# A change to a kernel

A Trainium2 kernel in Tile. Each change is traced through the code before it is run; then its result is given, and at the end why.

## The inputs

From the reference program:

~~~python
D_MODEL = 1024
BATCH = 1
SEQ = 512
DEPTH = 2
HEAD_DIM = 64
MIX_WIDTH = D_MODEL
ATT_Q_HEADS = (MIX_WIDTH // 2) // HEAD_DIM
ATT_KV_HEADS = 2
ATT_GROUP = ATT_Q_HEADS // ATT_KV_HEADS
ATT_WIDTH = ATT_Q_HEADS * HEAD_DIM
ATT_KV_WIDTH = ATT_KV_HEADS * HEAD_DIM
WINDOW = 128
BLOCK = 128
RWKV_HEADS = (MIX_WIDTH // 4) // HEAD_DIM
RWKV_WIDTH = RWKV_HEADS * HEAD_DIM
DECAY_LORA = 64
ICLR_LORA = 64
GATE_LORA = 128
RWKV_GN_EPS = 64e-5
CONV_WIDTH = MIX_WIDTH - ATT_WIDTH - RWKV_WIDTH
CONV_K = 3
ATT_PROJ_WIDTH = ATT_WIDTH + 2 * ATT_KV_WIDTH
RWKV_SIZES = (RWKV_WIDTH, RWKV_WIDTH, RWKV_WIDTH, DECAY_LORA, ICLR_LORA, GATE_LORA)
RWKV_PROJ_WIDTH = 3 * RWKV_WIDTH + DECAY_LORA + ICLR_LORA + GATE_LORA
CONV_PROJ_WIDTH = 3 * CONV_WIDTH
PROJ_WIDTH = ATT_PROJ_WIDTH + RWKV_PROJ_WIDTH + CONV_PROJ_WIDTH
D_FF = 2816
N_MOD = 9
EPS = 1e-6
kernel_name = "hymba_style_hybrid_swa_rwkv7_shortconv_macaron_adaln"
_drawn_inputs = setup_inputs
def setup_inputs(seed: int = 0) -> dict:
    key = jax.random.key(seed)
    ks = iter(jax.random.split(key, 32))
    nrm = lambda shape, s: jax.random.normal(next(ks), shape, jnp.float32) * s
    L, D = DEPTH, D_MODEL
    return {
        'x': nrm((BATCH, SEQ, D), 1.0),
        'c': nrm((BATCH, D), 1.0),
        'w_ada': nrm((L, D, N_MOD * D), 0.1 * D ** -0.5),
        'b_ada': nrm((L, N_MOD * D), 0.01),
        'g_ffn1': 1.0 + nrm((L, D), 0.05),
        'w_ffn1_in': nrm((L, D, 2 * D_FF), D ** -0.5),
        'w_ffn1_out': nrm((L, D_FF, D), D_FF ** -0.5),
        'g_mix': 1.0 + nrm((L, D), 0.05),
        'w_mix_in': nrm((L, D, PROJ_WIDTH), D ** -0.5),
        'w_mix_out': nrm((L, MIX_WIDTH, D), MIX_WIDTH ** -0.5),
        'att_q_gain': 1.0 + nrm((L, HEAD_DIM), 0.05),
        'att_k_gain': 1.0 + nrm((L, HEAD_DIM), 0.05),
        'att_sinks': nrm((L, ATT_Q_HEADS), 1.0),
        'rwkv_mu': jax.random.uniform(next(ks), (L, RWKV_PROJ_WIDTH), jnp.float32),
        'rwkv_w0': jax.random.uniform(next(ks), (L, RWKV_WIDTH), jnp.float32, -6.0, -1.0),
        'rwkv_w_w2': nrm((L, DECAY_LORA, RWKV_WIDTH), 0.1 * DECAY_LORA ** -0.5),
        'rwkv_a0': nrm((L, RWKV_WIDTH), 0.1),
        'rwkv_a_w2': nrm((L, ICLR_LORA, RWKV_WIDTH), 0.1 * ICLR_LORA ** -0.5),
        'rwkv_g_w2': nrm((L, GATE_LORA, RWKV_WIDTH), GATE_LORA ** -0.5),
        'rwkv_k_k': 1.0 + nrm((L, RWKV_WIDTH), 0.1),
        'rwkv_k_a': 1.0 + nrm((L, RWKV_WIDTH), 0.1),
        'rwkv_r_k': nrm((L, RWKV_HEADS, HEAD_DIM), 0.1),
        'rwkv_gn_w': 1.0 + nrm((L, RWKV_WIDTH), 0.05),
        'rwkv_gn_b': nrm((L, RWKV_WIDTH), 0.01),
        'conv_w': nrm((L, CONV_K, CONV_WIDTH), CONV_K ** -0.5),
        'g_ffn2': 1.0 + nrm((L, D), 0.05),
        'w_ffn2_in': nrm((L, D, 2 * D_FF), D ** -0.5),
        'w_ffn2_out': nrm((L, D_FF, D), D_FF ** -0.5),
    }
def setup_inputs(seed=0):
    import zlib
    import numpy as np
    out = dict(_drawn_inputs(seed))
    spreads = {}
    factors = {'att_q_gain': 6.777,
     'att_k_gain': 7.327,
     'att_sinks': 12.419,
     'rwkv_w_w2': 8.0,
     'rwkv_a0': 3.526,
     'rwkv_a_w2': 3.645,
     'rwkv_gn_w': 3.338,
     'rwkv_gn_b': 8.0}
    for name, (base, spread) in spreads.items():
        noise = np.random.default_rng([zlib.crc32(name.encode()), seed]).standard_normal(out[name].shape)
        drawn = base * np.exp(spread * noise) if base else spread * noise
        out[name] = __import__('jax').numpy.asarray(drawn.astype(out[name].dtype))
    for name, factor in factors.items():
        out[name] = (out[name] * factor).astype(out[name].dtype)
    return out
~~~

## The kernel

This version passes the check below. Parts that the changes do not touch are left out, as marked.

~~~python
import math
from contextlib import ExitStack, contextmanager, nullcontext
import concourse.bass as bass
import concourse.tile as tile
from concourse import mybir
from concourse._compat import with_exitstack
F32 = mybir.dt.float32
F32R = mybir.dt.float32r
I32 = mybir.dt.int32
AF = mybir.ActivationFunctionType
ALU = mybir.AluOpType
AXL = mybir.AxisListType
ORDER = mybir.DependencyInfo(mybir.DependencyClass.Sync, mybir.DependencyReason.DATA)
P = 128
D = 1024
T = 512
L = 2
KD = D // P
FF = 2816
NF = FF // P
EPS = 1e-6
GN_EPS = 64e-5
NB = T // P
CH = 64
NC = T // CH
HB = math.exp(-0.5) / 2
BASE = 16
QE = False
TILES = ("key", "value", "q0", "q1", "q2", "q3", "lo", "k0", "r0", "v0", "c0", "u0", "o0", "k1", "r1", "v1", "gate", "c1", "u1", "o1")
STEPS = ("c0","w1","S00","x0","w1","C00","x1","c1","w1",4,"q0","q1",4,"q2","q3","D01","x2","x3","T0",4,"q4","q5","D02","x4","x5",4,"q6","q7",2,"T1",2,"u","D03","v","x6","x7","D11",2,"r","S10",1,"a0","a1","C10",1,"n0","n1","a2","l0","a3","l1","n2","n3",2,"S12","a4","l2","a5","l3",2,"C12","S13","n4","n5","a6","l4","a7","l5",2,"C13","n6","n7",1,"l6","l7",1)
PAD = 26
GAP = 448
GROUPS = ((0, 12), (12, 22))
DOTS = {
    (0, 0): {1: (0, 1, 2, 3, 4, 5, 6, 7), 2: (0, 1, 2, 3, 0), 3: (1, 2, 3), 4: (0, 1, 2, 3, 1), 5: (4, 5, 6, 7), 6: (4, 5, 6, 7), 7: (4, 5, 6, 7), 8: (5, 6, 7, 5), 9: (6, 7, 6), 10: (7, 7)},
    (0, 6): {2: (0, 1, 2, 3), 3: (4, 5, 6, 7), 4: (2, 3, 4, 5), 5: (6, 7, 2, 3), 6: (5, 6, 7, 4), 7: (5, 6, 7, 4), 8: (5, 6, 7, 5), 9: (6, 7, 6), 10: (7, 7)},
    (1, 6): {2: (0, 1), 3: (4, 5), 4: (2, 3), 5: (6, 7)},
}
DOTS[1, 0] = DOTS[0, 6]
MIX_DOTS = ("q1", "q2", "q3", "lo", "k0", "r0")
RWKV_WORK, ATT_WORK, FILL_WORK = 29.8, 15.2, 129.6
def _columns(spec):
    cols, n = {}, 0
    for name, w in spec:
        cols[name] = (n, n + w)
        n += w
    return cols, n
PAR, NPAR = _columns((
# ... lines 49 to 52 left out
CON, NCON = _columns((
# ... lines 54 to 57 left out
def trunk_kernel(ctx, tc, ins, out, layers=L, phases=("ffn1", "mix", "ffn2")):
    nc = tc.nc
    PSUM = bass.MemoryType.PSUM
    const = ctx.enter_context(tc.tile_pool(name="const", bufs=1))
    small_ = ctx.enter_context(tc.tile_pool(name="small", bufs=2))
    hp_ = ctx.enter_context(tc.tile_pool(name="hres", bufs=1))
    wp = ctx.enter_context(tc.tile_pool(name="wp", bufs=3))
    hn0 = ctx.enter_context(tc.tile_pool(name="hn0", bufs=2))
    hnp = ctx.enter_context(tc.tile_pool(name="hnp", bufs=2 * KD - 2))
    hnp.tile([P, GAP // 4], F32, name="gap", tag="gap", bufs=1)
    sp = ctx.enter_context(tc.tile_pool(name="sp", bufs=2))
    ps = ctx.enter_context(tc.tile_pool(name="ps", bufs=4, space=PSUM))
    dram = ctx.enter_context(tc.tile_pool(name="dram", bufs=1, space=bass.MemoryType.DRAM))
    tt, stt, ts = nc.vector.tensor_tensor, nc.vector.scalar_tensor_tensor, nc.vector.tensor_scalar
    act, mm = nc.scalar.activation, nc.tensor.matmul
    def E(name="e", dt=F32):
        return sp.tile([P, T], dt, name=name, tag="e", bufs=4)
    BANKS = ("mm", "r0", "r1", "x")
    turn = [0]
    def psum(shape, name, tag="x"):
        return ps.tile(shape, F32, name=name, tag=tag, bufs=2)
    def psmm(tags=("mm",)):
        turn[0] += 1
        return psum([P, T], "ps_mm", tags[turn[0] % len(tags)])
    def mm3(acc, w, k, x, sl, start, stop):
        wH, wL, xH, xL = w[0][:, k], w[1][:, k], x[0][:, sl], x[1][:, sl]
        mm(acc, wH, xH, start=start, stop=False)
        mm(acc, wH, xL, start=False, stop=False)
        mm(acc, wL, xH, start=False, stop=stop)
    def mm6(acc, w, k, x, start, stop):
        for n, (a, b) in enumerate(((0, 0), (0, 1), (1, 0))):
            for sl in HALVES:
                mm(acc[:, sl], w[a][:, k], x[b][:, sl], start=start and n == 0 and sl is HALVES[0], stop=stop and n == 2, skip_group_check=True)
    def split(hi, lo, src):
        nc.scalar.copy(hi, src)
        return nc.vector.tensor_sub(lo, src, hi.bitcast(F32))
    def rows_of(k, names):
        pool = hnp if k else hn0
        return tuple(pool.tile([P, T], F32R, name=n, tag="hn") for n in names)
    ALL = slice(0, T)
    HALVES = (slice(0, T // 2), slice(T // 2, T))
    rows = (slice(0, CH), slice(CH, P))
    cT = const.tile([P, KD], F32, name="cT")
    nc.sync.dma_start(cT, ins["cT"])
    con = const.tile([P, NCON], F32, name="con")
    nc.sync.dma_start(con[:, :P], ins["con"][:, :P])
    h = [hp_.tile([P, T], F32, name=f"h{i}") for i in range(KD)]
    par = const.tile([P, L, NPAR], F32, name="par")
    nc.sync.dma_start(par, ins["par"])
    const.tile([P, PAD], F32, name="pad")
    cact = const.tile([P, KD], F32, name="cact")
    act(cact, cT, AF.Silu)
    ones_f = sp.tile([P, P], F32, name="ones_f", tag="e", bufs=4)
    nc.vector.memset(ones_f, 1.0)
    ones_r = const.tile([P, P], F32R, name="ones_r")
    nc.scalar.copy(ones_r, ones_f)
    ones = ones_r.bitcast(F32)
    zero = const.tile([P, CH], F32, name="zero")
    nc.vector.memset(zero, 0.0)
    part = const.tile([P, 1], F32, name="part")
    nc.vector.memset(part, 1.0 / 32)
    vals = {}
    for name, v in (("eps", EPS), ("eps64", 64 * EPS), ("gneps", GN_EPS), ("nhb", -HB)):
        t = const.tile([P, 1], F32, name=f"v_{name}")
        nc.vector.memset(t, v)
        vals[name] = t
    def prm(l, name):
        a, b = PAR[name]
        return par[:, l, a:b]
    def cst(name):
        a, b = CON[name]
        return con[:, a:b]
    def rep(name, n):
        a = cst(name)
        return a.unsqueeze(1).to_broadcast([P, n, a.shape[1]])
    def rep2(name, n):
        a = cst(name)
        return a.unsqueeze(1).unsqueeze(1).to_broadcast([P, 2, n, a.shape[1]])
    mod = {}
    todo = [(l, i, k) for l in range(layers) for i in range(9) for k in range(KD)][2 * KD :]
    def ada_dot(out_, w, crep):
        stt(w, w, 1.0, crep, ALU.mult, ALU.mult, accum_out=out_)
    silu_c = []
    def ada_plan(plan, bufs, crow):
        begun, last, done, rows = {}, [], [0], {}
        for p, own in plan:
            last.extend((p, b, todo.pop(0)) for b in own)
        def load(p):
            for n in range(done[0], len(last)):
                q, b, (l, i, k) = last[n]
                if n in rows or q > p + 1 or any(last[m][1] == b for m in range(done[0], n)):
                    continue
                rows[n] = bufs[b]
                nc.gpsimd.dma_start(bufs[b], ins["wadaT"][l, i, k])
        def dot(p, behind=None):
            n = done[0]
            if n == len(last) or last[n][0] != p:
                return
            l, i, k = last[n][2]
            if (l, i) not in mod:
                mod[l, i] = const.tile([P, KD], F32, name=f"mod{l}_{i}")
            k0 = begun.setdefault((l, i), k)
            with tc.issue_after(behind.ins) if behind else nullcontext():
                ada_dot(mod[l, i][:, k : k + 1], rows[n], crow[0])
                if k == KD - 1 or n == len(last) - 1:
                    v = mod[l, i][:, k0 : k + 1]
                    tt(v, v, prm(l, "b_ada")[:, i * KD + k0 : i * KD + k + 1], ALU.add)
            done[0] += 1
            load(p)
        return load, dot
    def new_ss():
        return sp.tile([P, T], F32, name="ss", tag="ss")
    def add_ss(ss, i, sl=ALL):
        if ss is None:
            return
        if i == 0:
            act(ss[:, sl], h[0][:, sl], AF.Square)
        else:
            sq = square(i, sl)
            tt(ss[:, sl], ss[:, sl], sq, ALU.add)
    def square(i, sl):
        sq = E("sq")[:, sl]
        act(sq, h[i][:, sl], AF.Square)
        return sq
    def norm(l, g, ish, isc, ss, whole_=False):
        hn = [rows_of(k, ("hnH", "hnL")) for k in range(KD)]
        gm = small_.tile([P, KD], F32, name="gmod", tag="gmod")
        rstd = {}
        def scale(ks=slice(0, KD)):
            stt(gm[:, ks], mod[l, isc][:, ks], 1.0, prm(l, g)[:, ks], ALU.add, ALU.mult)
        def stats(sl):
            pt = psum([P, 2], "ps_ss")
            for b in range(2):
                mm(pt[:, b : b + 1], ss[:, sl][:, b * P : (b + 1) * P], ones[:, :1], start=True, stop=True)
            r = E("rstd")[:, :2]
            act(r, pt, AF.Sqrt, bias=vals["eps"], scale=1.0 / D)
            nc.vector.reciprocal(r, r)
            rstd[sl.start] = r
        def spread(sl):
            r, pt = rstd[sl.start], psum([P, T // 2], "ps_rstd", "r0" if sl.start and not whole_ else "x")
            for b in range(2):
                mm(pt[:, b * P : (b + 1) * P], r[:, b : b + 1].to_broadcast([P, P]), cst("ident"), start=True, stop=True)
            rstd[sl.start] = pt
        queue = []
        def apply(sl, ks):
            for i in ks:
                a, sh = hn[i][0][:, sl], mod[l, ish][:, i : i + 1]
                t = E("hn_t")[:, : T // 2]
                stt(t, h[i][:, sl], gm[:, i : i + 1], rstd[sl.start], ALU.mult, ALU.mult)
                queue.append((i, sl, t, sh, act(a, t, AF.Identity, bias=sh)))
                if len(queue) > 1:
                    low()
        def low():
            i, sl, t, sh, a = queue.pop(0)
            return a, stt(hn[i][1][:, sl], t, sh, hn[i][0][:, sl].bitcast(F32), ALU.add, ALU.subtract)
# ... lines 213 to 216 left out
    def load_w(src, n=KD, raw=None, pair=None, here=False):
        w = raw or wp.tile([P, KD, P], F32, name="wraw", tag="wraw", bufs=2)
        wH, wL = pair or (wp.tile([P, KD, P], F32R, name=x, tag=x, bufs=4) for x in ("wH", "wL"))
        if not here:
            loads.append(nc.sync.dma_start(w[:, :n], src))
        lows[0] = split(wH[:, :n], wL[:, :n], w[:, :n])
        return wH, wL
    @contextmanager
    def behind_all(marks):
        with ExitStack() as stack:
            for m in marks:
                stack.enter_context(tc.issue_after(m.ins))
            yield
    def projector(srcs, hn, tags, pts=None, ahead=0, ready=None):
        ws, marks = ready or ([], ())
        def fetch(n):
            with behind_all(marks):
                ws.extend(load_w(s) for s in srcs[len(ws) : n])
        if pts is None:
# ... lines 236 to 238 left out
            for sl in (first_, second_):
                for k in range(KD):
                    for w, pt in zip(ws, pts):
                        mm3(pt[:, sl], w, k, hn[k], sl, k == 0 and sl is first_, k == KD - 1 and sl is second_)
                    yield
# ... lines 244 to 249 left out
        for n in range(n0, len(srcs)):
# ... lines 251 to 256 left out
            yield pt
    def residual(pt, i, gate, ss, sl=ALL):
        done = stt(h[i][:, sl], pt, gate[:, i : i + 1], h[i][:, sl], ALU.mult, ALU.add)
        add_ss(ss, i, sl)
        return done
    def last_residual(pt, i, gate, ss, sl):
        residual(pt, i, gate, None, sl)
        return None if ss is None else square(i, sl)
    HAND = {mybir.EngineType.DVE, mybir.EngineType.Activation}
    def close(tiles, gate, ss, steps, raws):
        stats, spread, apply, low, ahead = steps
        lo_, hi_ = HALVES
        def run(pt, seq, sl, first, at=()):
            for n, (w, k, x) in enumerate(seq):
                mm3(pt, w, k, x, sl, first and n == 0, n == len(seq) - 1)
                for m, f in at:
                    if m == n:
                        f()
        def half(i, pt, sl):
            return last_residual(pt, i, gate, ss, sl)
        def into_ss(sq, sl):
            if sq is not None:
                tt(ss[:, sl], ss[:, sl], sq, ALU.add)
        def bank():
            return psmm(BANKS[1:3])[:, : T // 2]
# ... lines 282 to 307 left out
    def ffn(l, w_in, w_pair, w_s, hn, im, ss, upcoming, then, ready, first=None, late=None):
        H2 = T // 2
        NP = NF // 2
        NU = (NP + 1) // 2
        lo_, hi_ = HALVES
        with tc.tile_pool(name="act", bufs=1) as ap_:
            com = {n: tuple(ap_.tile([P, 4, H2], F32R, name=x, tag="com", bufs=8) for x in ("comH", "comL")) for n in ("P1", "P2", "T3", "T4")}
            ap_.tile([P, (512 - GAP) // 4], F32, name="gap", tag="gap")
            R = [ap_.tile([P, 2, 2, T], F32, name="raw", tag="raw", bufs=NU) for _ in range(NU)]
# ... lines 317 to 319 left out
            tiles = (t for t in projector([w_in[l, j, g] for j in range(2 * n_first) for g in range(2)], hn, BANKS[:3], first, 1, ready) if t is not None)
            waiting, done, after, low = [], [None], [None], [None]
            def queue_behind(*marks):
                return behind_all([m for m in marks if m])
            def hl(w):
                pair = tuple(wp.tile([P, KD, P], F32R, name=x, tag=x, bufs=4) for x in ("wH", "wL"))
                low[0] = split(*pair, w)
                return pair
            order = {}
            def raw(src, tag=None, name=None, after_=None):
                w = (ap_.tile if tag else wp.tile)([P, KD, P], F32, name=tag or "wraw", tag=tag or "wraw", bufs=1 if tag else 2)
                with queue_behind(after[0], order.get(after_)):
                    order[name] = nc.sync.dma_start(w, src)
                return w
            def corner(X):
                return tt(X[:, 0, hi_], X[:, 1, hi_], X[:, 0, hi_], ALU.subtract)
            sums = {}
            def whole(n):
                for m, k in enumerate((2 * n, 2 * n + 4)):
                    for i in range(2):
                        tt(spare[2 * n + m][:, i], *(t.bitcast(F32) for t in hn[k + i]), ALU.add)
            def combine(name):
                tags = {"P1": "first", "P2": "sum1", "T3": "first"} if first else {"P1": "crep", "P2": "sum1", "T3": "crep"}
                q = sums["P2"] if name == "T4" else ap_.tile([P, 4, H2], F32, name="q", tag=tags[name], bufs=1)
# ... lines 344 to 357 left out
            def prod(pt, w, x, start, parts=(0, 1)):
                for i in parts:
                    for k in range(4):
                        wH, wL = (t[:, 4 * i + k] for t in w)
                        mm(pt[:, i], wH, x[k][0], start=start and i + k == 0, stop=False, skip_group_check=True)
                        mm(pt[:, i], wH, x[k][1], start=False, stop=False, skip_group_check=True)
                        last = mm(pt[:, i], wL, x[k][0], start=False, stop=k == 3, skip_group_check=True)
                return last
# ... lines 366 to 369 left out
            def begin_rows():
                crow.append(ap_.tile([P, D], F32, name="crow", tag="crep", bufs=1))
                nc.sync.dma_start(crow[0], silu_c[0])
            def dots(behind, p):
                dot_(p, behind)
            def pair_in(p):
                load_rows(p)
                A = lambda g, kh: w_pair[l, p, g, kh]
                turns = ("r0", "r1") if p % 2 else ("r1", "r0")
                pD, pF, pG = (psum([P, 2, H2], n, t) for n, t in zip(("ps_d", "ps_f", "ps_g"), ("mm",) + turns))
                X = R[p // 2][:, p % 2]
                half_ = lambda n: E(n).rearrange("p (i t) -> p i t", i=2)
                alone, second_ = p == n_first == 2, p == n_first + 1 == 3
                S = raw(A(1, 0), ("sum0", "sum1")[p % 2], after_="a00")
                nc.gpsimd.dma_start(S, A(1, 1), accum_op=ALU.add)
                with queue_behind(order["s2"] if second_ else None):
                    S_ = hl(S)
# ... lines 387 to 398 left out
                if alone:
                    a01 = raw(A(0, 1))
                    right = hl(a01)
                    front = prod(pG, right, B21, True, (0,))
                for f in waiting:
                    done[0] = f()
                waiting.clear()
                dots(done[0], p)
                with queue_behind(taken if alone else None):
# ... lines 408 to 438 left out
                def rest(between=None):
                    prod(pD, hl(raw(A(1, 1))), T4, False)
                    if between:
                        between()
                    return tt(X[:, :, lo_], gate, pD, ALU.mult)
                waiting.append(rest)
            S_, chain, ready_ = {}, {}, {}
            def queued(eng, *args, **kw):
                with queue_behind(chain.get(eng)):
                    chain[eng] = eng.dma_start(*args, **kw)
            def sum_of(u):
                n, src = 4 * size[u], [w_s[l, 1, kh, :, tall[u]].rearrange("p k m c -> p (k m) c") for kh in range(2)]
                if u < 5:
                    S_[u] = ap_.tile([P, KD, P], F32, name="sum", tag=("sum1", "third", "crep", "first", "sum0")[u], bufs=1)
                else:
                    S_[u] = hnp.tile([P, 4, P], F32, name="rowk", tag="hn")
                queued(nc.sync, S_[u][:, :n], src[0])
                queued(nc.gpsimd, S_[u][:, :n], src[1], accum_op=ALU.add)
                ready_["S", u] = [S_[u][:, :n]]
            def out_product(rest):
                cg = small_.tile([P, KD], F32, name="cg", tag="cg")
# ... lines 460 to 463 left out
                def block(ks, mh, kh):
                    return w_s[l, mh, kh, :, ks].rearrange("p k m c -> p (k m) c")
                def row_tile(k):
                    return (hn0 if k < 2 else hnp).tile([P, 4, P], F32, name="rowk", tag="hn")
                def load(name, u):
# ... lines 469 to 478 left out
                    elif name == "Y" and u < 4:
                        w = wp.tile([P, KD, P], F32, name="wraw", tag="wraw", bufs=2)
# ... lines 481 to 488 left out
                    elif name == "W":
                        early[u] = wp.tile([P, KD, P], F32, name="wraw", tag="wraw", bufs=2) if u != 2 else flat(spare[3]).rearrange("p (k c) -> p k c", c=P)
# ... lines 491 to 498 left out
                    if name == "A1":
                        pool, tag, bufs = (ap_, "com", 8) if u in (2, 3) else (wp, "wraw", 2)
                        w = pool.tile([P, KD, P], F32, name="wraw", tag=tag, bufs=bufs)
                        queued(nc.sync, w[:, :n], block(tall[u], 0, 1))
                    elif name == "A3":
                        if u < 5:
                            w = ap_.tile([P, KD, P], F32, name="sum", tag=("sum1", "third", "crep", "first", "sum0")[u], bufs=1)
                        else:
                            w = hnp.tile([P, 4, P], F32, name="rowk", tag="hn")
                        queued(nc.sync, w[:, :n], block(tall[u], 1, 1))
                    else:
# ... lines 510 to 514 left out
                        else:
                            queued(nc.gpsimd, w[:, :n], block(tall[u], 0, 1), accum_op=ALU.add)
                    ready_[name, u] = [w[:, :n]]
                def weights(name, u):
                    if name == "A3" and u > 1:
                        w = ap_.tile([P, 2, KD, P], F32R, name="wHL", tag="raw", bufs=NU)
                        pair = (w[:, 0], w[:, 1])
                    elif name == "A3":
                        pair = tuple(ap_.tile([P, KD, P], F32R, name=x, tag="com", bufs=8) for x in ("wH", "wL"))
                    else:
                        pair = tuple(wp.tile([P, KD, P], F32R, name=x, tag=x, bufs=4) for x in ("wH", "wL"))
                    at = 0
                    for m, w in enumerate(ready_.pop((name, u))):
                        n = w.shape[1]
                        if name == "S3" and 2 * u + m in late_rows:
                            tt(w, w, late_rows[2 * u + m], ALU.add)
                        split(*(x[:, at : at + n] for x in pair), w)
                        at += n
                    return pair
                def parts(u):
                    return (R[u][:, : size[u], i, sl] for i in range(2) for sl in (lo_, hi_))
                def halves(name, u):
                    a, d, b, c = parts(u)
                    x = ap_.tile([P, 2, 2, H2], F32R, name="xs", tag="com", bufs=8)
# ... lines 539 to 565 left out
                def prepare(t, ahead=2):
                    for d in dues.pop(t, ()):
                        load(*d)
                    v = t + ahead
                    if 0 <= v < len(units) and v not in made:
                        made.add(v)
                        q, u = units[v]
                        ready_[q, u] = weights(plan[q][0], u), halves(plan[q][1], u)
                def run(q, us, ms):
                    pt, start = plan[q][2:4]
                    for m in ms:
                        for u in us:
                            (wH, wL), x = ready_[q, u]
                            for k in range(size[u]):
                                for n, (w, y) in enumerate(((wH, 0), (wH, 1), (wL, 0))):
                                    mm(pt[m // 2][:, m % 2], w[:, 4 * k + m], x[:, y, k], start=start and u + k + n + m % 2 == 0, stop=u == NU - 1 and n == 2, skip_group_check=True)
                def finish(q, ms):
                    pt = plan[q][2]
                    for half, sl, ends in plan[q][4]:
                        for m in ms:
                            i = 4 * half + m
                            marks[0] = stt(h[i][:, sl], pt[m // 2][:, m % 2], cg[:, i : i + 1], h[i][:, sl], ALU.mult, ALU.add)
                            if ends and ss is None:
                                queued(nc.sync, out[i, :, sl], h[i][:, sl])
                            elif ends:
                                add_ss(ss, i, sl)
                marks = [None]
                def begin_loads():
                    for t in range(-6, 0):
                        prepare(t)
                rest(begin_loads)
                if ss is not None:
                    act(E("none")[:, :1], R[-1][:, 0, 0, :1], AF.Sqrt, bias=vals["eps"], scale=0.0)
                def unit(t):
                    q, u = units[t]
                    if q in (5, 6) and u >= NU - 2:
                        if u == NU - 1:
                            for g in range(2):
# ... lines 604 to 609 left out
                    else:
                        run(q, (u,), range(4))
                        if q == 0 and u == NU - 1:
                            for g in range(2):
                                nc.scalar.copy(pG[g], pD[g])
                end = 6 * NU
                def step(t):
                    q, u = units[t]
                    prepare(t)
                    if q and u == 1:
                        finish(q - 1, range(4))
                    if q == 4 and u:
                        a, d, b, c = parts(u - 1)
                        tt(b, a, b, ALU.subtract)
                    if q == 5 and not u:
                        a, d, b, c = parts(NU - 1)
                        tt(b, a, b, ALU.subtract)
# ... lines 627 to 642 left out
                def update(q, ms):
                    pt = plan[q][2]
                    half, sl, _ = plan[q][4][0]
                    for m in ms:
                        i = 4 * half + m
                        stt(h[i][:, sl], pt[m // 2][:, m % 2], cg[:, i : i + 1], h[i][:, sl], ALU.mult, ALU.add)
                def squares(sl, ms):
                    return [square(4 + m, sl) for m in ms]
                def total(sqs, sl):
                    for sq in sqs:
                        tt(ss[:, sl], ss[:, sl], sq, ALU.add)
                def nothing(t):
                    for _ in unit(t):
                        pass
                with tc.manual_schedule(engines=HAND):
# ... lines 658 to 696 left out
                    return ()
            when = dict(zip((9, 11, 12, 13, 14, 15) if first else range(6), (0, 1, "P1", "P2", "T3", "T4")))
            beside = lambda m: m in when and (combine if type(when[m]) is str else whole)(when[m])
            for p in range(NP):
                if p < n_first:
                    X = R[p // 2][:, p % 2]
                    for i in range(2):
# ... lines 704 to 706 left out
                        pu = next(tiles)
                        if j == 1 and not first:
                            load_rows(1)
                        if first and not crow:
                            begin_rows()
                            load_rows(0)
                        s = E("silu")
                        if first and j < 2:
                            rstd, bias = late
                            up = E("up")
                            tt(s, pg, rstd, ALU.mult)
                            act(s, s, AF.Silu, bias=bias[:, 2 * j : 2 * j + 1])
                            stt(up, pu, -1.0, rstd, ALU.mult, ALU.mult)
                            mark = stt(X[:, i], up, bias[:, 2 * j + 1 : 2 * j + 2], s, ALU.subtract, ALU.mult)
                        else:
                            act(s, pg, AF.Silu)
                            mark = stt(X[:, i], s, -1.0, pu, ALU.mult, ALU.mult)
                        if i:
                            mark = corner(X)
                        beside(2 * j + 1)
                        if first:
                            for _ in range(5 - i if p == 1 else 3):
                                dots(mark, p)
                else:
                    if not crow:
                        begin_rows()
                    after[0] = loads[-2] if p <= n_first + 1 else None
                    pair_in(p)
                    after[0] = None
            return out_product(waiting.pop())
    def mix(l, hn, ss, mp, then, ready):
        wi, wo1, wo2 = ins["wmi"], ins["wmo1"], ins["wmo2"]
        def small(name, w, bufs=2):
            return mp.tile([P, w], F32, name=name, tag=name, bufs=bufs)
        def pair(name):
            return rows_of(name != "y4", (name + "H", name + "L"))
        def S(q, name, shape=(P, T)):
            return mp.tile(list(shape), F32, name=f"{name}{q}", tag=f"s{q}", bufs=8)
        def U(q, name, shape):
            return mp.tile(shape, F32, name=f"{name}{q}", tag=f"u{q}", bufs=4)
        def EQ(q, name):
            return mp.tile([P, T], F32, name=name, tag=f"e{q}", bufs=2)
        def EA(name):
            return mp.tile([P, T], F32, name=name, tag="ea", bufs=3)
        def A(name):
            return mp.tile([P, T], F32, name=name, tag="att", bufs=2)
        def headsum(src, name, tag="x"):
            pt = psum([P, T], name, tag)
            mm(pt, cst("bones"), src, start=True, stop=True)
            return pt
        def behind(m, other):
            if other is not None:
                tc.add_manual_dep(m.ins, other.ins.name, ORDER, reason="neighbours on the array run together")
        chunks = lambda t: t.rearrange("p (c t) -> p c t", t=CH)
        blocks = lambda t: t.rearrange("p (b c) -> p b c", c=P)
        lw = mp.tile([P, 2 * P], F32, name="lw", tag="lw")
        nc.sync.dma_start(lw, ins["lora"][l])
        mu, cwp = prm(l, "mu"), prm(l, "cw")
        cm = small_.tile([P, KD], F32, name="cm", tag="cg")
        ts(cm, mod[l, 5], 1.0, None, ALU.add)
        done = set()
        k_, r_, v_, yr = {}, {}, {}, {}
        got = {}
        def shifted(pt, j, z):
            act(z, pt, AF.Copy, scale=got["om"][:, j : j + 1])
            got["moved"] = stt(z[:, 1:], pt[:, : T - 1], mu[:, j : j + 1], z[:, 1:], ALU.mult, ALU.add)
            return z
        def products():
            tiles = projector([wi[l, n] for n in range(20)], hn, ("mm",), ready=ready)
            later = []
            def tile_():
                pt = None
                while pt is None:
                    pt = next(tiles)
                    if pt is None:
                        for x in later:
                            x[0] -= 1
                        while later and later[0][0] == 0:
                            later.pop(0)[1]()
                        yield
                return pt
# ... lines 788 to 793 left out
            qr = mp.tile([P, 4, T], F32, name="qr", tag="qr")
# ... lines 795 to 797 left out
            into = {"r": r_, "k": k_, "v": v_}
            own = [U(1, n, [P, D]) for n in ("crow", "wada", "wada", "wada")]
            load_rows, dot = ada_plan([(n, (n % 3,)) for n in range(len(MIX_DOTS))], own[1:], own)
            nc.gpsimd.dma_start(own[0], silu_c[0])
            load_rows(1)
            for name in TILES:
                pt = yield from tile_()
# ... lines 805 to 812 left out
                    def scale_key(sq, kt):
                        pk = headsum(sq, "ps_ks")
                        rk = EA("rk")
                        act(rk, pk, AF.Sqrt, bias=vals["eps"], scale=1.0 / CH)
                        nc.vector.reciprocal(rk, rk)
                        stt(kt, kt, gqk, rk, ALU.mult, ALU.mult)
# ... lines 819 to 852 left out
                elif name == "gate":
                    gd = shifted(pt, 7, mp.tile([P, T], F32, name="gd", tag="gd"))
# ... lines 855 to 861 left out
                elif kind == "u":
                    u = EA("conv_u")
                    tt(u, pt, conv[q], ALU.mult)
                    cv = mp.tile([P, T], F32, name="conv_y", tag="cv", bufs=1) if q == 0 else EA("conv_y")
# ... lines 866 to 875 left out
                if seen >= {"key", "value", "q0", "q1", "q2", "q3"}:
                    done.add("att")
                for q in range(2):
                    if seen >= {"lo", f"k{q}", f"r{q}", f"v{q}"}:
                        done.add(f"rwkv{q}")
            xs = [pair(f"y{k}") for k in range(6)]
            for k in (4, 5):
                split(*xs[k], yc[k - 4])
            done.add("in")
            while "ya" not in done:
                yield "stuck"
            for k in range(4):
                split(*xs[k], qr[:, k])
            got["xs"] = xs
            for i in range(KD - 2):
                w = load_w(wo1[l, i, :, :6], 6)
                pt = psmm()
                for k in (4, 5, 0, 1, 2, 3):
                    mm6(pt, w, k, xs[k], k == 4, k == 3)
                    yield
                residual(pt, i, cm, None)
            last = []
            for i in (6, 7):
                hl = tuple(mp.tile([P, KD, P], F32R, name=x, tag="u0", bufs=4) for x in ("wH", "wL"))
                last.append((i, load_w(wo1[l, i], KD, None, hl), psmm()))
            got["last"] = last
            for i, w, pt in last:
# ... lines 903 to 906 left out
        def rwkv(q):
            R = f"r{q}"
# ... lines 909 to 950 left out
            AR = U(q, "AR", [P, 2, NC, CH])
# ... lines 952 to 960 left out
            def pairs(src, name, other):
                M = U(q, name, [P, 2, NB, 2, CH])
# ... lines 963 to 976 left out
            LT = B_[:, :, :, 0]
            dl = dram.tile([P, 2 * NB, CH], F32, name="dl", tag=f"dl{q}", bufs=2)
            nc.sync.dma_start(dl, LT.rearrange("p e b t -> p (e b) t"))
            NM = CH // BASE
            NT = 2 * NM * 2 * NB
            square = lambda t: t[:NT, : BASE * BASE].rearrange("p (t u) -> p t u", u=BASE)
            G = square(EQ(q, "G"))
# ... lines 984 to 989 left out
            V_ = square(EQ(q, "inv"))
            nc.gpsimd.memset(V_, 0.0)
            nc.gpsimd.memset(V_.rearrange("p t u -> p (t u)")[:, :: BASE + 1], 1.0)
            for s in range(BASE - 1):
                n = BASE - 1 - s
                t = mp.tile([NT, BASE * BASE // 4], F32, name="elim", tag=f"el{q}")[:, : n * (s + 1)].rearrange("p (t u) -> p t u", u=s + 1)
                tt(t, G[:, s, s + 1 :].unsqueeze(2).to_broadcast([NT, n, s + 1]), V_[:, s : s + 1, : s + 1].to_broadcast([NT, n, s + 1]), ALU.mult)
                tt(V_[:, s + 1 :, : s + 1], V_[:, s + 1 :, : s + 1], t, ALU.subtract)
            di = dram.tile([2 * NM, 2 * NB, BASE, BASE], F32, name="di", tag=f"di{q}", bufs=2)
            nc.sync.dma_start(di.rearrange("m n t u -> (m n) t u"), V_)
            C_ = EQ(q, "C")[:, : 2 * NB * BASE].rearrange("p (n u) -> p n u", u=BASE)
            for m in range(2 * NM):
                nc.sync.dma_start(C_[m * BASE : (m + 1) * BASE], di[m].rearrange("n t u -> t n u"))
            AX = U(q, "AX", [P, 2, NB, 2, CH])
            def tmajor(src, name):
                pt = psum([P, NB, P], name, R)
                for b in range(NB):
                    nc.tensor.transpose(pt[:, b], src[:, b * P : (b + 1) * P], cst("ident"))
                return pt
            def tcopy(src, name):
                t = blocks(S(q, name))
                nc.scalar.copy(t, tmajor(src, "ps_" + name))
                return t
            def alphas():
                pt = tmajor(AR[:, 0].rearrange("p c t -> p (c t)"), "ps_ta")
                for e in range(2):
                    nc.scalar.copy(AX[:, e, :, 0], pt[:, :, rows[e]])
# ... lines 1017 to 1037 left out
            T_ = S(q, "T", (P, 2, NB, CH))
            TT = S(q, "TT", (P, 2, NB, CH))
# ... lines 1040 to 1043 left out
            X = S(q, "X", (P, 2, NB, CH))
            def each(name, lhs, rhs):
                pt = psum([P, 2, NB, CH], name, R)
                for e in range(2):
                    for b in range(NB):
                        for c in range(2):
                            mm(pt[rows[c], e, b], lhs[rows[c], e, b], rhs[rows[c], e, b], start=True, stop=True)
                return pt
# ... lines 1052 to 1070 left out
            GT = chunks(S(q, "GT"))
            N = chunks(S(q, "N"))
# ... lines 1073 to 1089 left out
            RT = S(q, "RT")
# ... lines 1091 to 1098 left out
                        mm(pos[c][rows[e], 1, b], Wn[rows[c], e, b, CH:], B_[rows[c], e, b, 1], start=True, stop=False)
                    for c, e in ce:
                        mm(pos[c][rows[e], 1, b], vN[rows[c], b, rows[e]], K_[rows[c], e, b, 1], start=False, stop=True)
            for c, po in enumerate(pos):
                tt(chunks(RT)[:, c::2], po[:, 0], AR[:, 1, c::2], ALU.add)
                nc.scalar.copy(chunks(y)[:, c::2], po[:, 1])
            yield 2.2
            for c in range(1, NC - 1):
                pt = psum([P, CH], "ps_s", R)
                for e in range(2):
                    mm(pt[rows[e]], GT[rows[e], c], St[rows[e], c], start=True, stop=True)
                stt(St[:, c + 1], pt, pc[:, c : c + 1], N[:, c], ALU.mult, ALU.add)
                yield 0.6
# ... lines 1112 to 1126 left out
            if q == 0:
                got["gw"] = mp.tile([P, 2 * P], F32, name="gw", tag="lw")
                nc.sync.dma_start(got["gw"], ins["gw2"][l])
            while "gd" not in got:
                yield 0.0
            pg = psum([P, T], "ps_g", R)
# ... lines 1133 to 1136 left out
        def attention():
            kt, V, qr, rq = got["kt"], got["V"], got["qr"], got["rq"]
            snk = prm(l, "sinks").rearrange("p (i g) -> p g i", g=2)
            def scores(b):
                qs = slice(b * P, (b + 1) * P)
                both = [mp.tile([P, 4, P], F32, name="Sc", tag="Sc", bufs=2) for _ in range(2)]
                if b == 0:
                    for Sc in both:
                        nc.gpsimd.memset(Sc, -1e30)
                for i0 in (0, 2):
                    pts = [psum([P, 2, 2, P], "ps_sc") for _ in range(2)]
                    with tc.manual_schedule(engines={mybir.EngineType.PE}):
                        for i in range(2):
                            for g, pt in enumerate(pts):
# ... lines 1151 to 1154 left out
                                behind(m, free[0])
                    for Sc, pt in zip(both, pts):
                        if b:
                            nc.scalar.copy(Sc[:, i0 : i0 + 2], pt[:, :, 0])
# ... lines 1159 to 1180 left out
            def turned(b, Sc):
                pt = psum([P, 4, P], "ps_pt")
                for i in range(4):
                    nc.tensor.transpose(pt[:, i], Sc[:, i], cst("ident"))
                both = []
                for name, src in (("mc", b), ("mp", b - 1))[: 1 + (b > 0)]:
                    t = E("p" + name)
                    made[0] = tt(t.rearrange("p (i q) -> p i q", q=P), pt, rep(name, 4), ALU.mult)
                    both.append((t, src))
                return both
            for b in range(NB):
# ... lines 1192 to 1203 left out
                yield 1.0
            done.add("ya")
        prod = products()
        live, waiting = {}, {"rwkv0": lambda: rwkv(0), "rwkv1": lambda: rwkv(1), "att": attention}
        left, fill, credit = 2 * RWKV_WORK + ATT_WORK, FILL_WORK, 0.0
        more = True
        def product_step():
            nonlocal fill, credit, more
            step = next(prod, "end")
            more = step != "end"
            if step is None:
                credit -= 0.65
                fill -= 0.65
            else:
                credit = min(credit, 0.0)
        while more or live:
            for n in [n for n in waiting if n in done]:
                live[n] = waiting.pop(n)()
            if more and not live:
                product_step()
            for n in list(live):
                cost = next(live[n], None)
                if cost is None:
                    del live[n]
                else:
                    credit += cost * max(fill, 0.0) / max(left, 1.0)
                    left -= cost
                if cost == 0.0:
                    product_step()
                while credit > 0 and more:
                    product_step()
        xr = []
# ... lines 1236 to 1240 left out
        raws = mp.tile([P, 2, KD, P], F32, name="wraw", tag="qr")
        for n in range(2):
            w = load_w(wo2[l, n], 6)
            for d in range(3):
                i = 3 * n + d
                pt = psmm(BANKS[1:3])
                for k in range(2):
                    mm6(pt, w, 2 * d + k, xr[k], k == 0, k == 1)
                residual(pt, i, cm, ss)
            steps[-1](n, raws[:, n])
        xs = got["xs"] + xr
        seq = lambda w, ks: [(w, k, xs[k]) for k in ks]
        return close([(i, pt, seq(w, (6, 7)), seq(w, (4, 0, 1, 2, 3, 5, 6, 7))) for i, w, pt in got["last"]], cm, ss, steps, (None, None))
    what = {"ffn1": ("g1", 0), "mix": ("gm", 3), "ffn2": ("g2", 6)}
    seq = [(l, p) for l in range(layers) for p in phases]
    def normed(n, ss):
        l, p = seq[n]
        g, im = what[p]
        return norm(l, g, im, im + 1, ss, n > 0 and seq[n - 1][1] != "mix")
    def first_weights(n):
        l, p = seq[n]
        if p == "mix":
            return [ins["wmi"][l, k] for k in range(4)]
        return [ins["w1i" if p == "ffn1" else "w2i"][l, *divmod(k, 2)] for k in range(4)]
    def begin(pool):
# ... lines 1266 to 1268 left out
        col = {n: pool.tile([P, KD], F32, name=n, tag=n) for n in ("sum", "gb", "gm0", "sh0")}
        w4, wH, wL = (pool.tile([P, 4, KD, P], dt, name=n, tag=n) for n, dt in (("w4", F32), ("w4H", F32R), ("w4L", F32R)))
        src = ins["w1i"][0, :2].rearrange("j g p k c -> p (j g) k c")
        wa, row = {}, {}
        def fetch(i, m):
            wa[i, m] = pool.tile([P, 2, D], F32, name="wada", tag="wada", bufs=6)
            nc.sync.dma_start(wa[i, m], ins["wa0"][i, m])
        def fetch_w(m):
            ks = slice(2 * m, 2 * m + 2)
            nc.sync.dma_start(w4[:, :, ks], src[:, :, ks])
        def sums(i, m):
            pt = psum([P, 2 * P], "ps_ada")
            w = wa[i, m].rearrange("p a (k n) -> p (a k) n", n=2 * P)
            for k in range(KD):
                c = slice(32 * (k % 4), 32 * (k % 4) + 32)
                mm(pt[c], cact[:, k : k + 1].to_broadcast([P, 32]), w[:, k], start=k < 4, stop=k >= 4)
            x = wp.tile([P, 2 * P], F32, name="asum", tag="wL", bufs=4)
            nc.scalar.copy(x, pt)
            row[i, m] = x
        def columns(i, m):
            pt = psum([P, 2], "ps_col", "r0")
            for n in range(2):
                mm(pt[:, n : n + 1], row[i, m][:, n * P : (n + 1) * P], part, start=True, stop=True)
            made(i, m, pt)
        def dots(i, m):
            for n in range(2):
                ada_dot(col["sum"][:, 2 * m + n : 2 * m + n + 1], wa[i, m][:, n], crep)
            made(i, m, col["sum"][:, 2 * m : 2 * m + 2])
        def made(i, m, v):
            c = slice(2 * m, 2 * m + 2)
            if i:
                tt(col["sh0"][:, c], v, bsh[:, c], ALU.add)
                return
            tt(col["gm0"][:, c], v, g1[:, c], ALU.mult)
            tt(col["gm0"][:, c], col["gm0"][:, c], col["gb"][:, c], ALU.add)
            for k in (2 * m, 2 * m + 1):
                g = col["gm0"][:, k : k + 1]
                act(wH[:, :, k], w4[:, :, k], AF.Copy, scale=g)
                stt(wL[:, :, k], w4[:, :, k], g, wH[:, :, k].bitcast(F32), ALU.mult, ALU.subtract)
        hn_t = {}
        def normed(what_, k):
            c = slice(k, k + 1)
            if what_ == "a":
                hn.append(rows_of(k, ("hnH", "hnL")))
                hn_t[k] = E("hn_t")
                stt(hn_t[k], h[k], col["gm0"][:, c], rstd, ALU.mult, ALU.mult)
            elif what_ == "n":
                act(hn[k][0], hn_t[k], AF.Identity, bias=col["sh0"][:, c])
            else:
                stt(hn[k][1], hn_t[k], col["sh0"][:, c], hn[k][0].bitcast(F32), ALU.add, ALU.subtract)
# ... lines 1319 to 1321 left out
        def warm(n):
            for _ in range(n):
                mm(pw.rearrange("p (a b) -> p a b", b=P), ones_r, wide, start=True, stop=True)
        warm(3)
        crep = pool.tile([P, D], F32, name="crep", tag="crep")
        def c_row(hf):
            pt = psum([P, 4, P], "ps_crep")
            for k in range(4):
                mm(pt[:, k], cT[:, 4 * hf + k : 4 * hf + k + 1].to_broadcast([P, P]), cst("ident"), start=True, stop=True)
            act(crep[:, hf * 512 : hf * 512 + 512], pt.rearrange("p k n -> p (k n)"), AF.Silu)
        silu_c.append(dram.tile([P, D], F32, name="silu_c", tag="silu_c", bufs=1))
# ... lines 1333 to 1341 left out
        with tc.manual_schedule(engines=HAND | {mybir.EngineType.PE}):
            pss = psum([P, T], "ps_ss")
            sqs = {}
            def square_(k):
                sqs[k] = E("sq")
                act(sqs[k], h[k], AF.Square)
            def total(m):
                for c in range(4):
                    mm(pss[32 * c : 32 * c + 32], ones[:, :32], sqs[4 * m + c], start=m == 0, stop=m == 1, skip_group_check=True)
            def turned():
                x, pt = E("sst"), psum([P, NB], "ps_sst")
                nc.scalar.copy(x, pss)
                for b in range(NB):
                    mm(pt[:, b : b + 1], x[:, b * P : (b + 1) * P], part, start=True, stop=True)
                act(r, pt, AF.Sqrt, bias=vals["eps"], scale=1.0 / D)
            r = pool.tile([P, NB], F32, name="rstd_t", tag="rstd_t")
            pts = [psum([P, T], "ps_mm", tag) for tag in ("mm", "mm", "r1", "r0")]
            def spread():
                pt = psum([P, T], "ps_rstd", "r0")
                for b in range(NB):
                    mm(pt[:, b * P : (b + 1) * P], r[:, b : b + 1].to_broadcast([P, P]), cst("ident"), start=True, stop=True)
                nc.scalar.copy(rstd, pt)
            rstd = new_ss()
            groups = [(n, k) for m in range(4) for k in (2 * m, 2 * m + 1) for n in range(4)]
            def product():
                n, k = groups.pop(0)
                mm6(pts[n], (wH[:, n], wL[:, n]), k, xs[k], k == 0, k == KD - 1)
# ... lines 1369 to 1393 left out
        pt = psum([P, T], "ps_brow")
# ... lines 1395 to 1401 left out
        pt = psum([P, 4], "ps_bias")
        for n in range(4):
            mm(pt[:, n : n + 1], brow[:, n * P : (n + 1) * P], part, start=True, stop=True)
        bias = small_.tile([P, 4], F32, name="bias", tag="bias", bufs=1)
        nc.vector.tensor_copy(bias, pt)
        return hn, pts, (rstd, bias)
    with tc.tile_pool(name="first", bufs=1) as fp:
        hn, first, late = begin(fp)
    ready = None
    for n, (l, p) in enumerate(seq):
# ... lines 1412 to 1414 left out
        def then():
            if nss is None:
                return [lambda *_: None] * 5
            nhn, scale, *steps = normed(n + 1, nss)
            nxt.append(nhn)
            scale()
            srcs = first_weights(n + 1)
            return steps + [lambda k, raw, here=False: ws.append(load_w(srcs[k], KD, raw, None, here))]
        if p == "mix":
            with tc.tile_pool(name="mix", bufs=1) as mp:
# ... lines 1425 to 1428 left out
        first = None
# ... lines 1430 to 1465 left out
    def cols(v, n):
        return v.reshape(L, n, P).transpose(2, 0, 1)
    def twice(v):
        return np.concatenate([v, v], axis=1).T[:, :, None]
# ... lines 1470 to 1479 left out
    def lower(k, u, v):
        return (u >> (k + 1) == v >> (k + 1)) & ((u >> k) & 1 == 1) & ((v >> k) & 1 == 0)
# ... lines 1482 to 1486 left out
def kernel(**inputs):
    import numpy as np
    import concourse.bacc as bacc
    from concourse.bass_utils import run_bass_kernel_spmd
    arrays = {"in_" + k: v for k, v in lay_out({k: np.asarray(v) for k, v in inputs.items()}).items()}
    nc = bacc.Bacc("TRN2", target_bir_lowering=False, num_devices=1)
    ins = {k[3:]: nc.dram_tensor(k, v.shape, mybir.dt.from_np(v.dtype), kind="ExternalInput").ap() for k, v in arrays.items()}
    out = nc.dram_tensor("out", (KD, P, T), F32, kind="ExternalOutput").ap()
    with tile.TileContext(nc) as tc:
        trunk_kernel(tc, ins, out)
    res = run_bass_kernel_spmd(nc, [arrays], core_ids=[0])
    return np.ascontiguousarray(res.results[0]["out"].reshape(D, T).T)[None]
~~~

## The check

Each version is built for the chip and then run in the instruction-level simulator with its race detector on. The run must end, and the outputs must be finite and agree with the reference within bounds. A version can fail by a data race, a semaphore race, a deadlock, NaN or inf, wrong values, a read of memory that it has not written, or a refusal by the build. The simulator fills memory that was never written with NaN and refuses most reads of bytes that still belong to an earlier tile. Tile gives a tile its slot at its first write; tiles of one tag take their slots in the order in which the code first writes them, while other ready work may be reordered; a deadlock over slots is found when the kernel is built.

## Change 1, to the kernel above

~~~diff
--- before.py
+++ after.py
@@ -32,11 +32,12 @@
 GAP = 448
 GROUPS = ((0, 12), (12, 22))
 DOTS = {
-    (0, 0): {1: (0, 1, 2, 3, 4, 5, 6, 7), 2: (0, 1, 2, 3, 0), 3: (1, 2, 3), 4: (0, 1, 2, 3, 1), 5: (4, 5, 6, 7), 6: (4, 5, 6, 7), 7: (4, 5, 6, 7), 8: (5, 6, 7, 5), 9: (6, 7, 6), 10: (7, 7)},
-    (0, 6): {2: (0, 1, 2, 3), 3: (4, 5, 6, 7), 4: (2, 3, 4, 5), 5: (6, 7, 2, 3), 6: (5, 6, 7, 4), 7: (5, 6, 7, 4), 8: (5, 6, 7, 5), 9: (6, 7, 6), 10: (7, 7)},
-    (1, 6): {2: (0, 1), 3: (4, 5), 4: (2, 3), 5: (6, 7)},
+    (0, 0): {1: (0, 1, 2, 3, 4, 5, 6, 7), 2: (0, 1, 2, 3, 0), 4: (1, 2, 3), 5: (4, 5, 6, 7), 6: (4, 5, 6, 7), 7: (4, 5, 6, 7), 8: (5, 6, 7), 9: (6, 7), 10: (7,)},
+    (0, 6): {2: (0, 1, 2, 3), 3: (4, 5, 6, 7), 4: (2, 3, 4, 5), 5: (6, 7, 2, 3), 6: (5, 6, 7, 4), 7: (5, 6, 7, 4), 8: (5, 6, 7), 9: (6, 7), 10: (7,)},
+    (1, 6): {2: (0, 1), 3: (4, 5), 4: (2, 3)},
 }
 DOTS[1, 0] = DOTS[0, 6]
+LATE_DOTS = 8
 MIX_DOTS = ("q1", "q2", "q3", "lo", "k0", "r0")
 RWKV_WORK, ATT_WORK, FILL_WORK = 29.8, 15.2, 129.6
 def _columns(spec):
@@ -710,6 +711,8 @@
                         if first and not crow:
                             begin_rows()
                             load_rows(0)
+                        if first and j == 6:
+                            load_rows(3)
                         s = E("silu")
                         if first and j < 2:
                             rstd, bias = late
@@ -887,13 +890,23 @@
             for k in range(4):
                 split(*xs[k], qr[:, k])
             got["xs"] = xs
+            late = []
             for i in range(KD - 2):
+                if not late and "rwkv0" not in live and "rwkv0" not in waiting:
+                    late = [U(0, n, [P, D]) for n in ("crow", "wada", "wada", "wada")]
+                    load_late, late_dot = ada_plan([(n, (n % 3,)) for n in range(LATE_DOTS)], late[1:], late)
+                    nc.gpsimd.dma_start(late[0], silu_c[0])
+                    load_late(1)
+                    at = iter(range(LATE_DOTS))
                 w = load_w(wo1[l, i, :, :6], 6)
                 pt = psmm()
                 for k in (4, 5, 0, 1, 2, 3):
                     mm6(pt, w, k, xs[k], k == 4, k == 3)
                     yield
-                residual(pt, i, cm, None)
+                mark = residual(pt, i, cm, None)
+                if late and i > 0:
+                    for n, _ in zip(at, range(2 if i < KD - 3 else LATE_DOTS)):
+                        late_dot(n, mark)
             last = []
             for i in (6, 7):
                 hl = tuple(mp.tile([P, KD, P], F32R, name=x, tag="u0", bufs=4) for x in ("wH", "wL"))
~~~

### Trace

1. The hunks, in order.
   - `DOTS`: entries for (0,0), (0,6) (shared with (1,0)) and (1,6) are thinned. In (0,0) the three-row entry moves from p=3 to p=4. `LATE_DOTS = 8` is new.
   - `ffn`: at `first and j == 6` a `load_rows(3)` is added on the gpsimd DMA queue.
   - `products` in `mix`: when `rwkv0` is over, four `[P, D]` tiles of tag `u0` (bufs=4) and a second `ada_plan` of 8 rows are made. After `residual`, `late_dot` runs over an iterator `at`. It touches `mod`, `todo` and the `u0` slots.

2. Does `todo` still come out even? `todo` holds 2·9·8 − 16 = 128 rows.
   - Before: 42 + 33 + 33 + 8 + 2·6 = 128.
   - After: (0,0) is 8+5+3+4+4+4+3+2+1 = 34, (0,6) and (1,0) are 24+3+2+1 = 30 each, (1,6) is 6, the mixes are 2·(6+8) = 28. The sum is 128. `todo.pop(0)` never meets an empty list if each late plan is made once.

3. Are the rows planned in time for their readers? `todo` begins at (0,2,0).
   - After ffn1 of layer 0, 34 rows: `mod[0,2]` to `mod[0,5]` are full, and (0,6) has k=0,1.
   - `MIX_DOTS` adds (0,6,2..7), giving 40. The late plan holds exactly (0,7,0..7), giving 48.
   - The next norm is ffn2's, with `im` = 6, so it reads `mod[0,6]` and `mod[0,7]`. The late eight are all needed.
   - Then 78, 108, 122 and 128. Layer 1's norms need (1,0),(1,1) by 72, (1,3),(1,4) by 104, and (1,6),(1,7) by 120. Each holds by count. A group split across plans gets its bias by `k == KD - 1 or n == len(last) - 1`, each from its own `k0`.

4. Does p=4 of (0,0) get its rows loaded? `dot` at p=3 leaves at `last[n][0] != p`, so it loads nothing. p=1 calls `dots` 5+4 times for 8 rows and p=2 calls it 3+3 times for 5, so `done` is 13 at j=6. `load(3)` takes n=13..15, with p=4 ≤ 3+1 and buffers 1, 2, 3, none held by an earlier undone row. The added line supplies them. The tiles' allocation and some dot calls are in left-out lines.

5. Do the new `u0` tiles fit? `[P, D]` float32 is 4096 bytes per partition, as is `AR` (2·8·64 floats), and bufs=4 already exists, so nothing grows. The test `"rwkv0" not in live and "rwkv0" not in waiting` means that generator has finished emitting, so its own U(0) uses precede these first writes. The later `wH`/`wL` take the slots in turn after the plan's last accesses. No slot cycle shows. DMA into SBUF and a DVE `stt` from SBUF are legal operands.

6. Do the loads match the dots? `load_late(1)` admits q ≤ 2, rows 0, 1, 2 into buffers 0, 1, 2. `dot(2)` would then load row 3 into buffer 0, `dot(3)` row 4, and so on. This works provided p arrives as 0, 1, 2, 3 without a gap, because `dot` requires `last[done[0]][0] == p`.

7. Does p arrive without a gap? The lines are `at = iter(range(LATE_DOTS))` and `for n, _ in zip(at, range(2 if i < KD - 3 else LATE_DOTS)):`. `zip` draws from `at` first and only then finds the range empty, so the drawn value is lost. With the plan made at i=0:
   - i=1: (0,0), (1,1); then `at` gives 2, the range is exhausted, and 2 is gone. `late_dot(0)` and `late_dot(1)` run, and `done` is 2.
   - i=2: values 3 and 4, and 5 is lost. `last[2][0]` is 2, not 3 or 4, so both return.
   - i=3: values 6 and 7; both return. `at` is empty.
   - i=4, and i=5 with its range of 8: nothing remains.

   Only two of the eight rows are reduced.

8. Could the plan be made so late that the loss does not occur? At i=5 the range is 8 and `at` ends first, so all eight would run. At any i from 0 to 4, some trip with a range of 2 comes first and drops 2. So the emission of `rwkv0` must be placed.
   - Product steps cost 0.65, and each input tile takes about eight (the k trips of `projector`, partly left out). `rwkv0` becomes ready at `v0`, tile 10, about step 80, and `rwkv1` at `v1`, tile 16, about step 128.
   - Credit is about 129.6/74.8 at the start, but product steps already taken lower it to near 1.3 per unit of work. Steps 80 to 128 are 31 units of fill.
   - `rwkv0` then waits for `gd`, which the gate tile, tile 17, sets, and ends right after it, before the 20 tiles are done.
   - The six `wo1` products start after 20 tiles, about step 160, and last 36 steps.

   `rwkv0` is thus over at or just after i=0. Even several trips of error stay below i=5. If the plan were never made, `mod[0,7]` would not exist for the norm.

9. What reads the missing columns? `then()` calls `scale()`, which runs `stt(gm[:, ks], mod[l, isc][:, ks], 1.0, prm(l, g)[:, ks], ...)` over all eight columns unless its argument narrows it; `then` passes none. `mod[0,7]` is a const tile whose first write is `accum_out` into column 0, then column 1. Columns 2 to 7 have no writer in this version: that plan's dots stopped and `todo` has moved past them. Columns 0 and 1 also miss their bias, since that add waits for k=7 or the last row. The const tile is fresh under its own name, so those bytes were never written.

10. Remaining places. Row 2 is loaded into `wada` and never read; its slot is freed after the DMA, so no hang follows. `mark` is a VectorE instruction from `residual`, and `issue_after` orders the dots behind it on the same engine. The loss precedes any `DOTS` effect in later layers, and layer 1's mix repeats it.

11. Weighing: the row count and the slots close, but the iterator loses an index and the plan stalls after two rows. ffn2's first norm of layer 0 then reads six columns of `mod[0,7]` that nothing wrote. With NaN filling, the same fault could be named as NaN, but the unwritten read comes first. The forecast is a read of unwritten memory, on every schedule where the plan is made before i=5.

Verdict before the run: it reads memory that it has not written, or goes out of bounds (chance of passing: 4 in 100).

### Result

The version read memory that it had not written, or went out of bounds.

~~~text
RuntimeError: Attempt to read data for sbuf tensor mod0_7_7124 (id: 780) accessed memory that's partially uninitialized
~~~

## Trying a fix

Steps 6, 7 and 9 already found this fault: `mod0_7` in the message is `mod[0, 7]`, partially uninitialized. A repair has to hand `late_dot` every index from 0 to 7 once and in order. Drawing from the range before `at` does so; the other printed `zip` calls share no iterator between trips.

~~~diff
--- before.py
+++ after.py
@@ -906,5 +906,5 @@
                 mark = residual(pt, i, cm, None)
                 if late and i > 0:
-                    for n, _ in zip(at, range(2 if i < KD - 3 else LATE_DOTS)):
+                    for _, n in zip(range(2 if i < KD - 3 else LATE_DOTS), at):
                         late_dot(n, mark)
             last = []
~~~

With the plan made at i=0 or i=1, trips 1 to 4 reduce rows 0 to 7 in pairs; a later plan leaves its remainder to i=5. All eight columns and the bias then exist before `scale()`. Six more rows now pass through the `u0` slots ahead of the last weights, but no new tile is made, so space is unchanged. The main risk is the changed early plan, whose buffers and some calls stand in left-out lines. Chance of passing: 84 in 100.

The patched version passed the check.

The run confirms that handing `late_dot` its indices whole and in order clears the fault; the patched version was not run on a chip. The patch cures it and gives up no part of the change and no overlap. Which `i` makes the plan stays unproven. "Six more rows now pass through the `u0` slots" is false: six more are reduced, but row 2 was already loaded, so five more are loaded in each mix.

## Why change 1 failed

The rule comes from Python's `zip`, which draws from its first argument before it tests the second, and from the code's `dot`, which ignores a plan index out of turn. Before the change, 42 rows of ffn1 and six of `MIX_DOTS` filled all of `mod[0, 7]`. A chip would be harmed: six modulation columns hold stale bytes and columns 0 and 1 lack `b_ada`, so ffn2's gains are wrong by the code (not run).

The trace in hindsight. Steps 7 and 9 decided it and hold. One number in step 3 is false: "(1,3),(1,4) by 104". (0,2) to (0,8) are 56 rows and (1,0) to (1,4) are 40, so the count is 96; 108 are available, and the conclusion stands. Step 8's placing of `rwkv0` was an estimate that rests partly on left-out lines of `projector`; the failing run settles only that a plan was made before i=5. That the `stt` in `scale()` is the reader is likely, since the message does not name the instruction.

To carry over. When a change feeds a strictly ordered consumer from one iterator over several trips through `zip(it, range(n))`, run two trips by hand: an element drawn when the range ends is gone, and a consumer that ignores out-of-turn indices then stops silently.
